# A change to a kernel

A Trainium2 kernel in Tile. Each change is traced through the code before it is run; then its result is given, and at the end why.

## The inputs

From the reference program:

~~~python
D_MODEL = 1024
BATCH = 1
SEQ = 512
DEPTH = 2
N_MIXERS = 2
N_GLA = (DEPTH + 1) // 2
N_MLA = DEPTH // 2
EPS = 1e-6
GLA_HEADS = 4
GLA_DK = D_MODEL // 2 // GLA_HEADS
GLA_DV = D_MODEL // GLA_HEADS
GLA_GATE_RANK = 16
GLA_TAU = 16.0
GLA_CHUNK = 64
MLA_HEADS = 8
MLA_NOPE = 128
MLA_ROPE = 64
MLA_VDIM = 128
MLA_Q_RANK = 384
MLA_KV_RANK = 256
ROPE_THETA = 10000.0
Q_BLOCK = 128
D_FF = -(-8 * D_MODEL // (3 * 256)) * 256
kernel_name = "hybrid_gla_mla_adaln_trunk"
_drawn_inputs = setup_inputs
def setup_inputs(seed: int = 0) -> dict:
    key = jax.random.key(seed)
    ks = jax.random.split(key, 24)
    D = D_MODEL
    f32 = jnp.float32
    def w(k, shape, fan_in):
        return jax.random.normal(k, shape, f32) * (fan_in ** -0.5)
    def gain(k, shape):
        return 1.0 + 0.02 * jax.random.normal(k, shape, f32)
    x = jax.random.normal(ks[0], (BATCH, SEQ, D), f32)
    c = jax.random.normal(ks[1], (BATCH, D), f32)
    offsets = jax.random.randint(ks[2], (BATCH, 1), 0, 4096, dtype=jnp.int32)
    positions = offsets + jnp.arange(SEQ, dtype=jnp.int32)[None, :]
    gla_in = 2 * GLA_HEADS * GLA_DK + 2 * GLA_HEADS * GLA_DV + GLA_GATE_RANK
    mla_in = MLA_Q_RANK + MLA_KV_RANK + MLA_ROPE
    return {
        "x": x,
        "c": c,
        "positions": positions,
        "ada_w": w(ks[3], (DEPTH, D, 6 * D), D),
        "ada_b": 0.02 * jax.random.normal(ks[4], (DEPTH, 6 * D), f32),
        "norm_mix": gain(ks[5], (DEPTH, D)),
        "norm_ffn": gain(ks[6], (DEPTH, D)),
        "gla_w_in": w(ks[7], (N_GLA, D, gla_in), D),
        "gla_w_gate": w(ks[8], (N_GLA, GLA_GATE_RANK, GLA_HEADS * GLA_DK), GLA_GATE_RANK),
        "gla_b_gate": 0.1 * jax.random.normal(ks[9], (N_GLA, GLA_HEADS * GLA_DK), f32),
        "gla_g_out": gain(ks[10], (N_GLA, GLA_DV)),
        "gla_w_out": w(ks[11], (N_GLA, GLA_HEADS * GLA_DV, D), GLA_HEADS * GLA_DV),
        "mla_w_in": w(ks[12], (N_MLA, D, mla_in), D),
        "mla_g_q": gain(ks[13], (N_MLA, MLA_Q_RANK)),
        "mla_w_q_up": w(ks[14], (N_MLA, MLA_Q_RANK, MLA_HEADS * (MLA_NOPE + MLA_ROPE)), MLA_Q_RANK),
        "mla_g_kv": gain(ks[15], (N_MLA, MLA_KV_RANK)),
        "mla_w_kv_up": w(ks[16], (N_MLA, MLA_KV_RANK, MLA_HEADS * (MLA_NOPE + MLA_VDIM)), MLA_KV_RANK),
        "mla_w_out": w(ks[17], (N_MLA, MLA_HEADS * MLA_VDIM, D), MLA_HEADS * MLA_VDIM),
        "ffn_w_in": w(ks[18], (DEPTH, D, 2 * D_FF), D),
        "ffn_w_out": w(ks[19], (DEPTH, D_FF, D), D_FF),
        "final_norm": gain(ks[20], (D,)),
    }
def setup_inputs(seed=0):
    import zlib
    import numpy as np
    out = dict(_drawn_inputs(seed))
    spreads = {}
    factors = {'norm_mix': 3.167,
     'norm_ffn': 3.002,
     'gla_g_out': 5.271,
     'mla_g_q': 8.0,
     'mla_g_kv': 8.0,
     'final_norm': 2.957}
    for name, (base, spread) in spreads.items():
        noise = np.random.default_rng([zlib.crc32(name.encode()), seed]).standard_normal(out[name].shape)
        drawn = base * np.exp(spread * noise) if base else spread * noise
        out[name] = __import__('jax').numpy.asarray(drawn.astype(out[name].dtype))
    for name, factor in factors.items():
        out[name] = (out[name] * factor).astype(out[name].dtype)
    return out
~~~

## The kernel

This version passes the check below.

~~~python
from contextlib import ExitStack
import numpy as np
import concourse.bass as bass
import concourse.tile as tile
from concourse import mybir
from concourse._compat import with_exitstack
F32 = mybir.dt.float32
F32R = mybir.dt.float32r
BF16 = mybir.dt.bfloat16
I32 = mybir.dt.int32
AF = mybir.ActivationFunctionType
ALU = mybir.AluOpType
AX = mybir.AxisListType
PSUM = bass.MemoryType.PSUM
P = 128
D = 1024
S = 512
KD = D // P
NT = S // P
EPS = 1e-6
H = 4
DK = 128
DV = 256
RANK = 16
TAU = 16.0
MH = 8
NOPE = 128
ROPE = 64
VD = 128
QR = 384
KVR = 256
DFF = 2816
NFF = DFF // P
FF_CHUNKS = ((0, 8), (8, 15), (15, 22))
LEVELS = (1, 2, 4, 8, 16, 32, 64)
C_ADAB = 0
C_NMIX = 96
C_NFFN = 112
C_FIN = 128
C_GOUT = 136
C_BG = 138
C_GQ = 142
C_GKV = 145
C_FREQ = 147
NC_COL = 148
K_ID = 0
K_CAUS = 128
NK_COL = 256
MAGIC = 12582912.0
TWO_PI = 6.283185307179586476925286766559
def _parts(bits, n):
    v, out = TWO_PI, []
    for i in range(n):
        if i == n - 1:
            out.append(float(np.float32(v)))
            break
        e = int(np.floor(np.log2(abs(v)))) + 1
        q = 2.0 ** (e - bits)
        p = np.floor(v / q) * q
        out.append(float(p))
        v -= p
    return out
@with_exitstack
def trunk(ctx: ExitStack, tc: tile.TileContext, t: dict, out: bass.AP):
    nc = tc.nc
    cst = ctx.enter_context(tc.tile_pool(name="cst", bufs=1))
    wp = ctx.enter_context(tc.tile_pool(name="wp", bufs=3))
    ap_ = ctx.enter_context(tc.tile_pool(name="ada", bufs=2))
    ring = ctx.enter_context(tc.tile_pool(name="ring", bufs=1))
    sm = ctx.enter_context(tc.tile_pool(name="sm", bufs=4))
    att = ctx.enter_context(tc.tile_pool(name="att", bufs=2))
    psm = ctx.enter_context(tc.tile_pool(name="psm", bufs=4, space=PSUM))
    psa = ctx.enter_context(tc.tile_pool(name="psa", bufs=4, space=PSUM))
    NRING = 54
    def R(name, dt=F32, cols=S):
        return ring.tile([P, cols], dt, tag="ring", name=name, bufs=NRING)
    def bank(name):
        return psm.tile([P, S], F32, tag="mm", name=name)
    def abank(name):
        return psa.tile([P, S], F32, tag="aux", name=name)
    cols = cst.tile([P, NC_COL], F32, name="cols")
    kc = cst.tile([P, NK_COL], F32, name="kc")
    lm = cst.tile([P, 7 * 64], I32, name="lm")
    cact = cst.tile([P, D], F32, name="cact")
    x = [cst.tile([P, S], F32, name=f"x{k}") for k in range(KD)]
    ident = kc[:, K_ID:K_ID + P]
    ones = cst.tile([P, 1], F32, name="ones")
    nc.vector.memset(ones, 1.0)
    identr = cst.tile([P, P], F32R, name="identr")
    causr = cst.tile([P, P], F32R, name="causr")
    nc.scalar.dma_start(out=cact, in_=t["c"].to_broadcast([P, D]))
    nc.scalar.dma_start(out=cols, in_=t["cols"])
    nc.scalar.dma_start(out=kc, in_=t["kc"])
    nc.scalar.dma_start(out=lm, in_=t["lm"])
    for k in range(KD):
        nc.sync.dma_start(out=x[k], in_=t["x"][k])
    nc.scalar.activation(out=cact, in_=cact, func=AF.Silu)
    nc.vector.tensor_copy(out=identr, in_=ident)
    nc.vector.tensor_copy(out=causr, in_=kc[:, K_CAUS:K_CAUS + P])
    mod = [[cst.tile([P, KD], F32, name=f"mod{l}_{g}") for g in range(6)] for l in range(2)]
    def ada(l, g, k):
        n = g * KD + k
        w = ap_.tile([P, D], F32, tag="adaw", name="adaw")
        nc.sync.dma_start(out=w, in_=t["ada"][l * 48 + n])
        junk = ap_.tile([P, D], BF16, tag="junk", name="junk", bufs=1)
        m = mod[l][g][:, k:k + 1]
        acc = sm.tile([P, 1], F32, tag="adac", name="adac")
        nc.vector.scalar_tensor_tensor(out=junk, in0=w, scalar=1.0, in1=cact,
                                       op0=ALU.mult, op1=ALU.mult, accum_out=acc)
        nc.vector.tensor_tensor(out=m, in0=acc, in1=cols[:, C_ADAB + l * 48 + n:C_ADAB + l * 48 + n + 1],
                                op=ALU.add)
    gs_t = [[cst.tile([P, KD], F32, name=f"gs{l}_{j}") for j in range(2)] for l in range(2)]
    def gain(l, j, k):
        base = (C_NMIX if j == 0 else C_NFFN) + l * KD + k
        nc.vector.scalar_tensor_tensor(out=gs_t[l][j][:, k:k + 1], in0=mod[l][1 + 3 * j][:, k:k + 1],
                                       scalar=1.0, in1=cols[:, base:base + 1],
                                       op0=ALU.add, op1=ALU.mult)
    last = {}
    def wunit(src, n=1024, home=None):
        raw = wp.tile([P, 1024], F32, tag="raw", name="raw")
        nc.sync.dma_start(out=raw[:, :n], in_=src)
        if home is None:
            wh = wp.tile([P, 1024], F32R, tag="wh", name="wh")
            wl = wp.tile([P, 1024], F32R, tag="wl", name="wl")
        else:
            wh, wl = home
        nc.scalar.copy(out=wh[:, :n], in_=raw[:, :n])
        ins = nc.vector.tensor_tensor(out=wl[:, :n], in0=raw[:, :n], in1=wh[:, :n].bitcast(F32), op=ALU.subtract)
        last["w"] = ins.ins
        return wh, wl
    def mm3(ps, a, b, start, stop):
        (ah, al), (bh, bl) = a, b
        nc.tensor.matmul(ps, lhsT=ah, rhs=bh, start=start, stop=False)
        nc.tensor.matmul(ps, lhsT=ah, rhs=bl, start=False, stop=False)
        nc.tensor.matmul(ps, lhsT=al, rhs=bh, start=False, stop=stop)
    def sl(pair, *idx):
        return pair[0][idx], pair[1][idx]
    FULL = slice(0, S)
    HALVES = (slice(0, S // 2), slice(S // 2, S))
    def proj(ps, w, rhs, wk0=0, c=FULL):
        n = len(rhs)
        for k in range(n):
            wc = slice((wk0 + k) * P, (wk0 + k + 1) * P)
            mm3(ps[:, c], sl(w, slice(None), wc), sl(rhs[k], slice(None), c), k == 0, k == n - 1)
    def split(src, name, hi_scale=None):
        hi = R(name + "h", F32R)
        lo = R(name + "l", F32R)
        nc.scalar.copy(out=hi, in_=src)
        nc.vector.tensor_tensor(out=lo, in0=src, in1=hi.bitcast(F32), op=ALU.subtract)
        return hi, lo
    def rsqrt_small(y, v, n):
        y0 = sm.tile([P, n], I32, tag="rs_y", name="rs_y")
        nc.vector.tensor_scalar(out=y0, in0=v.bitcast(I32), scalar1=-0.5, scalar2=float(0x5F3759DF),
                                op0=ALU.mult, op1=ALU.add)
        cur = y0.bitcast(F32)
        for it in range(3):
            a = sm.tile([P, n], F32, tag="rs_a", name="rs_a")
            b = sm.tile([P, n], F32, tag="rs_b", name="rs_b")
            nc.vector.tensor_tensor(out=a, in0=cur, in1=cur, op=ALU.mult)
            nc.vector.scalar_tensor_tensor(out=b, in0=a, scalar=-0.5, in1=v, op0=ALU.mult, op1=ALU.mult)
            o = y if it == 2 else sm.tile([P, n], F32, tag="rs_o", name="rs_o")
            ins = nc.vector.scalar_tensor_tensor(out=o, in0=b, scalar=1.5, in1=cur, op0=ALU.add, op1=ALU.mult)
            cur = o
        last["rs"] = ins.ins
    def rstd_stats(acc, width, name, c=FULL):
        n = (c.stop - c.start) // P
        with tc.high_priority():
            st = abank(name + "_st")
            for i in range(n):
                nc.tensor.matmul(st[:, i:i + 1], lhsT=acc[:, c.start + i * P:c.start + (i + 1) * P], rhs=ones,
                                 start=(i == 0), stop=(i == n - 1))
            v = sm.tile([P, n], F32, tag="rs_v", name="rs_v")
            nc.vector.tensor_scalar(out=v, in0=st[:, :n], scalar1=1.0 / width, scalar2=EPS,
                                    op0=ALU.mult, op1=ALU.add)
            y = sm.tile([P, n], F32, tag="rs_f", name="rs_f")
            rsqrt_small(y, v, n)
        return y
    def rstd_spread(y, r, name, c=FULL):
        n = (c.stop - c.start) // P
        with tc.high_priority():
            bc = abank(name + "_bc")
            for i in range(n):
                nc.tensor.matmul(bc[:, i * P:(i + 1) * P], lhsT=y[:, i:i + 1].to_broadcast([P, P]), rhs=ident,
                                 start=(i == 0), stop=(i == n - 1))
            nc.scalar.copy(out=r[:, c], in_=bc[:, :n * P])
    def rstd_bcast(acc, width, name):
        r = R(name + "_r")
        rstd_spread(rstd_stats(acc, width, name), r, name)
        return r
    class SumSq:
        def __init__(self):
            self.acc = R("acc")
            self.begun = set()
        def add(self, src, c=FULL):
            if all(i in self.begun for i in range(c.start, c.stop, P)):
                sq = R("sq")
                nc.scalar.activation(out=sq[:, c], in_=src, func=AF.Square)
                nc.vector.tensor_tensor(out=self.acc[:, c], in0=self.acc[:, c], in1=sq[:, c], op=ALU.add)
            else:
                nc.scalar.activation(out=self.acc[:, c], in_=src, func=AF.Square)
                self.begun |= set(range(c.start, c.stop, P))
    def modulated(hk, k, l, j, rstd, c=FULL):
        hi, lo = hk
        u = R("u")
        nc.vector.scalar_tensor_tensor(out=u[:, c], in0=x[k][:, c], scalar=gs_t[l][j][:, k:k + 1], in1=rstd[:, c],
                                       op0=ALU.mult, op1=ALU.mult)
        sh = mod[l][3 * j][:, k:k + 1]
        nc.scalar.activation(out=hi[:, c], in_=u[:, c], func=AF.Identity, bias=sh)
        nc.vector.scalar_tensor_tensor(out=lo[:, c], in0=u[:, c], scalar=sh, in1=hi[:, c].bitcast(F32),
                                       op0=ALU.add, op1=ALU.subtract)
    def h_tiles():
        return [(R("hh", F32R), R("hl", F32R)) for _ in range(KD)]
    def residual(ps, k, l, j, ss, c=FULL):
        ins = nc.vector.scalar_tensor_tensor(out=x[k][:, c], in0=ps[:, c], scalar=mod[l][2 + 3 * j][:, k:k + 1],
                                             in1=x[k][:, c], op0=ALU.mult, op1=ALU.add)
        if ss is not None:
            ss.add(x[k][:, c], c)
        return ins
    def att_tiles():
        return (att.tile([P, 1664], F32R, tag="ah", name="ah"), att.tile([P, 1664], F32R, tag="al", name="al"))
    def att_split(dst, view, src, pview=lambda a: a):
        hi, lo = view(dst[0]), view(dst[1])
        nc.scalar.copy(out=hi, in_=pview(src))
        nc.vector.tensor_tensor(out=lo, in0=pview(src), in1=hi.bitcast(F32), op=ALU.subtract)
    NH = 3
    def out_proj(src, rhs, l, j, nk=KD):
        for n in range(KD):
            w = wunit(src[n], nk * P)
            ps = bank("op")
            proj(ps, w, rhs)
            residual(ps, n, l, j, None)
    def boundary(src, rhs, l, j, nk, name, also=None, grp=None, gl_=None, gj=None, take=None):
        ss = SumSq()
        A, B = HALVES
        nf = KD - NH
        for n in range(nf):
            w = wunit(src[n], nk * P)
            ps = bank("op")
            proj(ps, w, rhs)
            ins = residual(ps, n, l, j, ss)
            if also is not None:
                with tc.issue_after(ins.ins):
                    also(n)
                    if n >= 2:
                        also(n + 3)
        gw = []
        if grp is not None:
            gw = [wunit(grp[u], home=att_tiles()) for u in range(2)]
        ws = [wunit(src[n], nk * P) for n in range(nf, KD)]
        rstd = R("rstd")
        h = h_tiles() if grp is not None else None
        def half(n, c, cut_=None):
            ps = bank("op") if c is A else abank("op")
            for k in range(nk):
                wc = slice(k * P, (k + 1) * P)
                mm3(ps[:, c], sl(ws[n - nf], slice(None), wc), sl(rhs[k], slice(None), c), k == 0, k == nk - 1)
                if cut_ is not None and k == 2:
                    cut_()
            residual(ps, n, l, j, ss, c)
        def group(c, ps, ks):
            for k in ks:
                modulated(h[k], k, gl_, gj, rstd, c)
                for i in range(4):
                    wc = slice((k % 2) * S + i * P, (k % 2) * S + (i + 1) * P)
                    mm3(ps[i][:, c], sl(gw[k // 2], slice(None), wc), sl(h[k], slice(None), c),
                        k == 0, k == KD - 1)
        with tc.manual_schedule(engines={mybir.EngineType.PE}):
            for n in range(nf, KD):
                half(n, A)
            half(nf, B)
            ya = rstd_stats(ss.acc, D, name, A)
            half(nf + 1, B)
            half(nf + 2, B, lambda: rstd_spread(ya, rstd, name, A))
            if grp is None:
                yb = rstd_stats(ss.acc, D, name, B)
                rstd_spread(yb, rstd, name, B)
                return rstd
            with tc.issue_after(last["rs"]):
                gw += [wunit(grp[u]) for u in range(2, 4)]
                pa = [bank("fg") for _ in range(4)]
                group(A, pa, range(0, 2))
                yb = rstd_stats(ss.acc, D, name, B)
                group(A, pa, range(2, 6))
                rstd_spread(yb, rstd, name, B)
                group(A, pa, range(6, 8))
                pb = [abank("fg") for _ in range(4)]
                group(B, pb, range(0, 8))
            take(A, pa)
            take(B, pb)
        return h
    ss = SumSq()
    for k in range(KD):
        ss.add(x[k])
    rstd = rstd_bcast(ss.acc, D, "n0")
    h = h_tiles()
    pko = [bank(f"ko{i}") for i in range(4)] + [abank(f"ko{i}") for i in range(4, 6)]
    for k in range(KD):
        ada(0, 1, k)
        ada(0, 0, k)
        gain(0, 0, k)
        w = wunit(t["gla_ko"][k], 6 * P)
        modulated(h[k], k, 0, 0, rstd)
        for i in range(6):
            mm3(pko[i], sl(w, slice(None), slice(i * P, (i + 1) * P)), h[k], k == 0, k == KD - 1)
    wg = R("wg")
    nc.sync.dma_start(out=wg[:RANK], in_=t["wg"])
    wgh, wgl = R("wgh", F32R), R("wgl", F32R)
    nc.scalar.copy(out=wgh[:RANK], in_=wg[:RANK])
    nc.vector.tensor_tensor(out=wgl[:RANK], in0=wg[:RANK], in1=wgh[:RANK].bitcast(F32), op=ALU.subtract)
    gh, gl = R("glrh", F32R), R("glrl", F32R)
    nc.scalar.copy(out=gh[:RANK], in_=pko[0][:RANK])
    nc.vector.tensor_tensor(out=gl[:RANK], in0=pko[0][:RANK], in1=gh[:RANK].bitcast(F32), op=ALU.subtract)
    qk = {}
    def take(nm, hd, ps):
        r = R(nm)
        if nm == "q":
            nc.scalar.mul(r, ps, DK ** -0.5)
        else:
            nc.scalar.copy(out=r, in_=ps)
        qk[(nm, hd)] = r
    heads = {}
    def log_gate(hd):
        ps = abank("gate")
        c = slice(hd * DK, (hd + 1) * DK)
        mm3(ps, (wgh[:RANK, c], wgl[:RANK, c]), (gh[:RANK], gl[:RANK]), True, True)
        b = cols[:, C_BG + hd:C_BG + hd + 1]
        a = R("lga")
        nc.scalar.activation(out=a, in_=ps, func=AF.Abs, bias=b)
        nc.scalar.activation(out=a, in_=a, func=AF.Exp, scale=-1.0)
        nc.scalar.activation(out=a, in_=a, func=AF.Ln, bias=1.0)
        la = R("la")
        nc.vector.tensor_scalar(out=la, in0=ps, scalar1=b, scalar2=0.0, op0=ALU.add, op1=ALU.min)
        nc.vector.tensor_tensor(out=la, in0=la, in1=a, op=ALU.subtract)
        e1 = R("e1")
        nc.scalar.activation(out=e1, in_=la, func=AF.Exp, scale=1.0 / TAU)
        tt = R("tt")
        off, prev, n = 0, la, S
        offs = {}
        while n > 2:
            n //= 2
            pv = prev.rearrange("p (a b) -> p a b", b=2)
            nc.vector.tensor_tensor(out=tt[:, off:off + n], in0=pv[:, :, 0], in1=pv[:, :, 1], op=ALU.add)
            offs[S // n] = off
            prev = tt[:, off:off + n]
            off += n
        et = R("et")
        nc.scalar.activation(out=et[:, :off], in_=tt[:, :off], func=AF.Exp, scale=1.0 / TAU)
        heads[hd] = dict(e1=e1, et=et, offs=offs)
    def head_setup(hd):
        d = heads[hd]
        qs, kr = qk[("q", hd)], qk[("k", hd)]
        dg = R("dg")
        ps = abank("lv0")
        for i in range(NT):
            c = slice(i * P, (i + 1) * P)
            nc.tensor.matmul(ps[:, c], lhsT=kr[:, c], rhs=qs[:, c], start=(i == 0), stop=(i == NT - 1))
        nc.vector.tensor_tensor(out=dg.rearrange("p (a b) -> p a b", b=P),
                                in0=ps.rearrange("p (a b) -> p a b", b=P),
                                in1=ident[:, None, :].to_broadcast([P, NT, P]), op=ALU.mult)
        qf = R("qf")
        nc.vector.tensor_tensor(out=qf, in0=qs, in1=d["e1"], op=ALU.mult)
        d.update(kr=kr, qf=qf, dg=dg)
    def level(hd, li, s):
        d = heads[hd]
        kr, qf, dg = d["kr"], d["qf"], d["dg"]
        ps = abank("lv")
        for i in range(NT):
            c = slice(i * P, (i + 1) * P)
            nc.tensor.matmul(ps[:, i * 64:(i + 1) * 64], lhsT=kr[:, c],
                             rhs=qf[:, c].rearrange("p (a b s) -> p a b s", b=2, s=s)[:, :, 1, :],
                             start=(i == 0), stop=(i == NT - 1))
        na = 64 // s
        o = dg.rearrange("p (t a b s) -> p t a b s", t=NT, b=2, s=s)[:, :, :, 1, :]
        mk = lm[:, li * 64:(li + 1) * 64]
        dd = ps[:, :256]
        if 1 < s < 64:
            mk = mk.rearrange("p (a s) -> p a s", s=s)[:, None, :, :].to_broadcast([P, NT, na, s])
            dd = dd.rearrange("p (t a s) -> p t a s", t=NT, s=s)
        else:
            o = o.rearrange("p t a s -> p t (a s)")
            mk = mk[:, None, :].to_broadcast([P, NT, 64])
            dd = dd.rearrange("p (t a) -> p t a", t=NT)
        nc.vector.copy_predicated(out=o, mask=mk, data=dd)
    def decay(hd, s):
        d = heads[hd]
        e = d["e1"] if s == 1 else d["et"][:, d["offs"][s]:d["offs"][s] + S // s]
        na = S // (2 * s)
        ev = e.rearrange("p (a b) -> p a b", b=2)
        qv = d["qf"].rearrange("p (a b s) -> p a b s", b=2, s=s)[:, :, 1, :]
        kv = d["kr"].rearrange("p (a b s) -> p a b s", b=2, s=s)[:, :, 0, :]
        nc.vector.tensor_tensor(out=qv, in0=qv, in1=ev[:, :, 0:1].to_broadcast([P, na, s]), op=ALU.mult)
        nc.vector.tensor_tensor(out=kv, in0=kv, in1=ev[:, :, 1:2].to_broadcast([P, na, s]), op=ALU.mult)
    def scores(hd):
        d = heads[hd]
        kr, qf = d["kr"], d["qf"]
        pa = abank("od_a")
        pb = abank("od_b")
        c = [slice(i * P, (i + 1) * P) for i in range(NT)]
        nc.tensor.matmul(pa[:, 0:P], lhsT=kr[:, c[0]], rhs=qf[:, c[1]], start=True, stop=False)
        nc.tensor.matmul(pa[:, P:2 * P], lhsT=kr[:, c[2]], rhs=qf[:, c[3]], start=False, stop=True)
        decay(hd, 128)
        nc.tensor.matmul(pb[:, 0:256], lhsT=kr[:, c[0]], rhs=qf[:, 256:512], start=True, stop=False)
        nc.tensor.matmul(pb[:, 256:512], lhsT=kr[:, c[1]], rhs=qf[:, 256:512], start=False, stop=True)
        a = att_tiles()
        at4 = lambda x, o, n, step, cnt: bass.AP(x.tensor, x.offset + o, [list(x.ap[0]), [step, cnt], [1, n]])
        two = lambda w: (lambda x: x.rearrange("p (a b) -> p a b", b=w))
        att_split(a, lambda x: at4(x, 0, P, S, 4), d["dg"], two(P))
        att_split(a, lambda x: at4(x, P, P, 2 * S, 2), pa[:, :256], two(P))
        att_split(a, lambda x: at4(x, 256, 256, 384, 2), pb, two(256))
        d["a"] = a
    def att_pv(po, v, vc, a):
        for j in range(NT):
            n = S - j * P
            mm3(po[:, j * P:], sl(v[j], slice(None), vc), sl(a, slice(None), slice(j * S, j * S + n)),
                j == 0, j == NT - 1)
    vt = {}
    def v_units(g):
        pv = [bank(f"v{i}") for i in range(NT)]
        for u in range(4):
            w = wunit(t["gla_v"][g * 4 + u])
            for kk in range(2):
                k = 2 * u + kk
                for i in range(NT):
                    mm3(pv[i], sl(h[k], slice(None), slice(i * P, (i + 1) * P)),
                        sl(w, slice(None), slice(kk * S, (kk + 1) * S)), k == 0, k == KD - 1)
            if u == 3:
                for i in range(NT):
                    vt[(g, i)] = split(pv[i], "v")
            yield
    def pv_head(hd):
        d = heads[hd]
        g, hh = divmod(hd, 2)
        ssq = SumSq()
        o = []
        for dv in range(2):
            ps = abank("pv")
            att_pv(ps, [vt[(g, j)] for j in range(NT)], slice(hh * DV + dv * P, hh * DV + (dv + 1) * P), d["a"])
            ot = R("o")
            nc.scalar.copy(out=ot, in_=ps)
            ssq.add(ot)
            o.append(ot)
        return o, rstd_bcast(ssq.acc, DV, "no")
    oh = {}
    sr = {}
    def r_tile(n):
        w = wunit(t["gla_r"][n])
        ps = bank("r")
        proj(ps, w, h)
        sr[n] = R("sr")
        nc.scalar.activation(out=sr[n], in_=ps, func=AF.Silu)
    def o_out(hd, o, rs):
        for dv in range(2):
            u = R("ou")
            nc.vector.scalar_tensor_tensor(out=u, in0=o[dv], scalar=cols[:, C_GOUT + dv:C_GOUT + dv + 1],
                                           in1=rs, op0=ALU.mult, op1=ALU.mult)
            last["o"] = nc.vector.tensor_tensor(out=u, in0=u, in1=sr[hd * 2 + dv], op=ALU.mult)
            oh[hd * 2 + dv] = split(u, "oh")
    def qk_rest(i):
        nm, hd = (("k", 2), ("q", 3), ("k", 3))[i]
        w = wunit(t["gla_qk"][i])
        ps = bank("qk")
        proj(ps, w, h)
        take(nm, hd, ps)
    take("q", 0, pko[1])
    take("k", 0, pko[2])
    log_gate(0)
    take("q", 1, pko[3])
    take("k", 1, pko[4])
    log_gate(1)
    take("q", 2, pko[5])
    head_setup(0)
    head_setup(1)
    qk_rest(0)
    log_gate(2)
    log_gate(3)
    head_setup(2)
    qk_rest(1)
    qk_rest(2)
    head_setup(3)
    fill = v_units(0)
    for li, s in enumerate(LEVELS):
        for hd in range(H):
            level(hd, li, s)
            decay(hd, s)
        next(fill, None)
    for _ in fill:
        pass
    scores(0)
    scores(1)
    fill = v_units(1)
    next(fill)
    r0 = pv_head(0)
    next(fill)
    r1 = pv_head(1)
    next(fill)
    next(fill)
    scores(2)
    r_tile(0)
    r_tile(1)
    o_out(0, *r0)
    scores(3)
    r_tile(2)
    r_tile(3)
    o_out(1, *r1)
    r2 = pv_head(2)
    r_tile(4)
    r_tile(5)
    o_out(2, *r2)
    r3 = pv_head(3)
    with tc.issue_after(last["o"].ins):
        for k in range(KD):
            ada(0, 2, k)
    r_tile(6)
    r_tile(7)
    o_out(3, *r3)
    oh = [oh[i] for i in range(KD)]
    pend_ada = [(0, 5, k) for k in range(KD)] + [(1, g, k) for g in (1, 0, 2, 4, 3, 5) for k in range(KD)]
    def more_ada(n):
        for _ in range(min(n, len(pend_ada))):
            l, g, k = pend_ada.pop(0)
            ada(l, g, k)
            if g in (1, 4):
                gain(l, g // 3, k)
    def also(n):
        ada(0, 4, n)
        ada(0, 3, n)
        gain(0, 1, n)
    rot = {}
    def rotary():
        pos = R("pos", I32)
        nc.sync.dma_start(out=pos, in_=t["pos"].to_broadcast([P, S]))
        ang = R("ang")
        nc.vector.tensor_copy(out=ang, in_=pos)
        nc.vector.tensor_scalar(out=ang, in0=ang, scalar1=cols[:, C_FREQ:C_FREQ + 1], scalar2=None, op0=ALU.mult)
        kk_ = R("kk")
        def reduce_by(magic, parts):
            nc.vector.tensor_scalar(out=kk_, in0=ang, scalar1=1.0 / TWO_PI, scalar2=magic, op0=ALU.mult, op1=ALU.add)
            nc.vector.tensor_scalar(out=kk_, in0=kk_, scalar1=-magic, scalar2=None, op0=ALU.add)
            for p in parts:
                nc.vector.scalar_tensor_tensor(out=ang, in0=kk_, scalar=-p, in1=ang, op0=ALU.mult, op1=ALU.add)
        reduce_by(MAGIC * 4096.0, _parts(7, 7))
        reduce_by(MAGIC, _parts(11, 4))
        PI = TWO_PI / 2
        nc.vector.tensor_scalar(out=ang, in0=ang, scalar1=3.1415925, scalar2=-3.1415925, op0=ALU.min, op1=ALU.max)
        sin, cos = R("sin"), R("cos")
        nc.scalar.activation(out=sin, in_=ang, func=AF.Sin)
        nc.scalar.activation(out=ang, in_=ang, func=AF.Abs)
        nc.vector.tensor_scalar(out=ang, in0=ang, scalar1=-1.0, scalar2=PI / 2, op0=ALU.mult, op1=ALU.add)
        nc.scalar.activation(out=cos, in_=ang, func=AF.Sin)
        rot["sin"], rot["cos"] = sin, cos
    def ffn(l, prev):
        act = {}
        def glu(i, pg, pu, c=FULL):
            if i not in act:
                act[i] = R("acth", F32R), R("actl", F32R)
            hi, lo = act[i]
            sg = R("sg")
            nc.scalar.activation(out=sg[:, c], in_=pg[:, c], func=AF.Silu)
            ins = nc.vector.tensor_tensor(out=sg[:, c], in0=sg[:, c], in1=pu[:, c], op=ALU.mult)
            nc.scalar.copy(out=hi[:, c], in_=sg[:, c])
            nc.vector.tensor_tensor(out=lo[:, c], in0=sg[:, c], in1=hi[:, c].bitcast(F32), op=ALU.subtract)
            return ins
        def take(c, ps):
            glu(0, ps[0], ps[1], c)
            glu(1, ps[2], ps[3], c)
        h = prev(grp=t["ffn_s"][l * 4:(l + 1) * 4], gl_=l, gj=1, take=take)
        for ci, (a, b) in enumerate(FF_CHUNKS):
            for i in range(max(a, 2), b):
                pr = []
                for gu in range(2):
                    w = wunit(t["ffn_in"][l * 40 + (i - 2) * 2 + gu])
                    ps = bank("f")
                    proj(ps, w, h)
                    pr.append(ps)
                ins = glu(i, *pr)
                if l == 0:
                    with tc.issue_after(ins.ins):
                        more_ada(3)
                        if i == 16:
                            rotary()
            src, rhs = t[f"ffn_o{ci}"][l * KD:(l + 1) * KD], [act[i] for i in range(a, b)]
            if ci < 2:
                out_proj(src, rhs, l, 1, nk=b - a)
        return lambda **kw: boundary(src, rhs, l, 1, b - a, f"nf{l}", **kw)
    nxt = ffn(0, lambda **kw: boundary(t["gla_wo"], oh, 0, 0, KD, "nm0", also=also, **kw))
    kvraw = [R("kvraw") for _ in range(2)]
    kraw = R("kraw")
    cqraw = [R("cqraw") for _ in range(3)]
    def take_c(c, ps):
        for r, p_ in zip(kvraw + [kraw, cqraw[0]], ps):
            nc.scalar.copy(out=r[:, c], in_=p_[:, c])
    h = nxt(grp=t["mla_in"], gl_=1, gj=0, take=take_c)
    def latent(raw, gcol, width, name):
        s2 = SumSq()
        for r in raw:
            s2.add(r)
        rs = rstd_bcast(s2.acc, width, name)
        o = []
        for i, r in enumerate(raw):
            nc.vector.scalar_tensor_tensor(out=r, in0=r, scalar=gcol[:, i:i + 1], in1=rs,
                                           op0=ALU.mult, op1=ALU.mult)
            o.append(split(r, name))
        return o
    ckv = latent(kvraw, cols[:, C_GKV:C_GKV + 2], KVR, "ckv")
    for i in range(2):
        w = wunit(t["mla_in2"][i])
        ps = bank("cq")
        proj(ps, w, h)
        nc.scalar.copy(out=cqraw[1 + i], in_=ps)
    sin, cos = rot["sin"], rot["cos"]
    krb = R("krb")
    HP = P // 2
    nc.vector.tensor_tensor(out=krb[:HP], in0=kraw[HP:], in1=sin[HP:], op=ALU.mult)
    nc.vector.tensor_tensor(out=krb[HP:], in0=kraw[:HP], in1=sin[:HP], op=ALU.mult)
    nc.vector.tensor_tensor(out=kraw, in0=kraw, in1=cos, op=ALU.mult)
    nc.vector.tensor_tensor(out=kraw[:HP], in0=kraw[:HP], in1=krb[:HP], op=ALU.subtract)
    nc.vector.tensor_tensor(out=kraw[HP:], in0=kraw[HP:], in1=krb[HP:], op=ALU.add)
    krh, krl = split(kraw, "krp")
    mv = {}
    def v_half(half):
        w = wunit(t["mla_v"][half])
        for i in range(NT):
            ps = abank("mv")
            for k in range(2):
                mm3(ps, sl(ckv[k], slice(None), slice(i * P, (i + 1) * P)),
                    sl(w, slice(None), slice(k * S, (k + 1) * S)), k == 0, k == 1)
            mv[(half, i)] = split(ps, "mv")
    oh2 = []
    qn, kn = {}, {}
    def kn_proj(half):
        w = wunit(t["mla_kn"][half])
        for hd in range(4 * half, 4 * half + 4):
            pk = bank("pk")
            proj(pk, w, ckv, wk0=2 * (hd % 4))
            kn[hd] = split(pk, "kn")
    v_half(0)
    kn_proj(0)
    gq = cst.tile([P, 3], F32, name="gq")
    nc.vector.tensor_scalar(out=gq, in0=cols[:, C_GQ:C_GQ + 3], scalar1=(NOPE + ROPE) ** -0.5, scalar2=None,
                            op0=ALU.mult)
    cq = latent(cqraw, gq, QR, "cq")
    qstack = {}
    def rope_group(g):
        pr = []
        for i in range(2):
            w = wunit(t["mla_qr"][g * 2 + i], 3 * P)
            ps = bank("qr")
            proj(ps, w, cq)
            pr.append(ps)
        r1, r2, tmp = R("r1"), R("r2"), R("tmp")
        nc.vector.tensor_tensor(out=r1, in0=pr[0], in1=cos, op=ALU.mult)
        nc.vector.tensor_tensor(out=tmp, in0=pr[1], in1=sin, op=ALU.mult)
        nc.vector.tensor_tensor(out=r1, in0=r1, in1=tmp, op=ALU.subtract)
        tmp = R("tmp")
        nc.vector.tensor_tensor(out=r2, in0=pr[0], in1=sin, op=ALU.mult)
        nc.vector.tensor_tensor(out=tmp, in0=pr[1], in1=cos, op=ALU.mult)
        nc.vector.tensor_tensor(out=r2, in0=r2, in1=tmp, op=ALU.add)
        s1 = split(r1, "r1s")
        s2 = split(r2, "r2s")
        for j in range(4):
            st = R("qst", F32R)
            rows = slice(j * 32, (j + 1) * 32)
            for n, src in enumerate((s1[0], s1[1], s2[0], s2[1])):
                nc.gpsimd.dma_start(out=st[n * 32:(n + 1) * 32], in_=src[rows])
            qstack[g * 4 + j] = st
    def qn_proj(hd):
        w = wunit(t["mla_qn"][hd], 3 * P)
        pq = bank("pq")
        proj(pq, w, cq)
        qn[hd] = split(pq, "qn")
    def mla_head(hd):
        q, k_ = qn.pop(hd), kn.pop(hd)
        st = qstack.pop(hd)
        ptile = []
        for qt in range(NT):
            n = (qt + 1) * P
            qc = slice(qt * P, (qt + 1) * P)
            ps = bank("sc")
            mm3(ps[:, :n], sl(q, slice(None), qc), (k_[0][:, :n], k_[1][:, :n]), True, False)
            nc.tensor.matmul(ps[:, :n], lhsT=st[:, qc], rhs=krh[:, :n], start=False, stop=False)
            nc.tensor.matmul(ps[:, :n], lhsT=st[:, qc], rhs=krl[:, :n], start=False, stop=False)
            nc.tensor.matmul(ps[:, n - P:n], lhsT=identr, rhs=causr, start=False, stop=True)
            mx = sm.tile([P, 1], F32, tag="mx", name="mx")
            nc.vector.tensor_reduce(out=mx, in_=ps[:, :n], axis=AX.X, op=ALU.max, negate=True)
            p = R("p")
            sum_ = sm.tile([P, 1], F32, tag="sum", name="sum")
            nc.scalar.activation(out=p[:, :n], in_=ps[:, :n], func=AF.Exp, bias=mx, accum_out=sum_)
            inv = sm.tile([P, 1], F32, tag="inv", name="inv")
            nc.vector.reciprocal(out=inv, in_=sum_)
            nc.vector.tensor_scalar(out=p[:, :n], in0=p[:, :n], scalar1=inv, scalar2=None, op0=ALU.mult)
            ptile.append(p)
        a = att_tiles()
        for j in range(NT):
            tp = abank("tp")
            for qt in range(j, NT):
                nc.tensor.transpose(out=tp[:, (qt - j) * P:(qt - j + 1) * P], in_=ptile[qt][:, j * P:(j + 1) * P],
                                    identity=ident)
            n = S - j * P
            att_split(a, lambda x: x[:, j * S:j * S + n], tp[:, :n])
        po = abank("po")
        half, hh = divmod(hd, 4)
        att_pv(po, [mv[(half, j)] for j in range(NT)], slice(hh * VD, (hh + 1) * VD), a)
        oh2.append(split(po, "oh2"))
    rope_group(0)
    qn_proj(0)
    qn_proj(1)
    for hd in range(MH):
        if hd + 2 < MH:
            qn_proj(hd + 2)
        if hd == 2:
            rope_group(1)
        if hd == 3:
            v_half(1)
            kn_proj(1)
        mla_head(hd)
    nxt = ffn(1, lambda **kw: boundary(t["mla_wo"], oh2, 1, 0, KD, "nm1", **kw))
    rstd = nxt()
    for c in HALVES:
        for k in range(KD):
            y = R("y")
            nc.vector.scalar_tensor_tensor(out=y[:, c], in0=x[k][:, c], scalar=cols[:, C_FIN + k:C_FIN + k + 1],
                                           in1=rstd[:, c], op0=ALU.mult, op1=ALU.mult)
            nc.sync.dma_start(out=out[k][:, c], in_=y[:, c])
def _pack(inp):
    f = lambda n: np.ascontiguousarray(np.asarray(inp[n]))
    d = {}
    def kouter(cols_list):
        w = np.concatenate(cols_list, axis=1)
        return np.ascontiguousarray(w.reshape(w.shape[0] // P, P, w.shape[1]))
    def outer(w):
        K, N = w.shape
        return np.ascontiguousarray(
            w.reshape(K // P, P, N // P, P).transpose(2, 1, 0, 3).reshape(N // P, P, K))
    def pairs(w):
        K, N = w.shape
        return np.ascontiguousarray(
            w.reshape(K // 256, 2, P, N).transpose(0, 2, 1, 3).reshape(K // 256, P, 2 * N))
    d["x"] = np.ascontiguousarray(f("x")[0].T.reshape(KD, P, S))
    d["c"] = f("c").reshape(1, D)
    d["pos"] = f("positions").reshape(1, S)
    aw = f("ada_w")
    d["ada"] = np.ascontiguousarray(aw.transpose(0, 2, 1).reshape(96, P, D))
    colv = np.zeros((P, NC_COL), np.float32)
    def put(base, v):
        v = np.asarray(v).reshape(-1, P).T
        colv[:, base:base + v.shape[1]] = v
    put(C_ADAB, f("ada_b"))
    put(C_NMIX, f("norm_mix"))
    put(C_NFFN, f("norm_ffn"))
    put(C_FIN, f("final_norm"))
    put(C_GOUT, f("gla_g_out"))
    put(C_BG, f("gla_b_gate"))
    put(C_GQ, f("mla_g_q"))
    put(C_GKV, f("mla_g_kv"))
    inv_freq = (10000.0 ** (-np.arange(0, ROPE, 2) / ROPE)).astype(np.float32)
    put(C_FREQ, np.tile(inv_freq, 4))
    d["cols"] = colv
    kcv = np.zeros((P, NK_COL), np.float32)
    kcv[:, K_ID:K_ID + P] = np.eye(P, dtype=np.float32)
    kcv[:, K_CAUS:K_CAUS + P] = np.where(np.arange(P)[None, :] > np.arange(P)[:, None], np.float32(-1e30), 0)
    d["kc"] = kcv
    j = np.arange(P)[:, None]
    lms = []
    for s in LEVELS:
        a = np.arange(64)[None, :] // s
        lms.append(((j // (2 * s) == a) & ((j // s) % 2 == 0)).astype(np.int32))
    d["lm"] = np.ascontiguousarray(np.concatenate(lms, axis=1))
    gw = f("gla_w_in")[0]
    q, k, v, r, glr = np.split(gw, [H * DK, 2 * H * DK, 2 * H * DK + H * DV, 2 * H * DK + 2 * H * DV], axis=1)
    glr = np.concatenate([glr, np.zeros((D, P - RANK), np.float32)], axis=1)
    hc = lambda w, i: w[:, i * DK:(i + 1) * DK]
    d["gla_ko"] = kouter([glr, hc(q, 0), hc(k, 0), hc(q, 1), hc(k, 1), hc(q, 2)])
    d["gla_qk"] = outer(np.concatenate([hc(k, 2), hc(q, 3), hc(k, 3)], axis=1))
    d["gla_v"] = np.concatenate([pairs(v[:, :512]), pairs(v[:, 512:])])
    d["gla_r"] = outer(r)
    d["wg"] = f("gla_w_gate")[0]
    d["gla_wo"] = outer(f("gla_w_out")[0])
    fi = f("ffn_w_in")
    fo = f("ffn_w_out")
    s_, u_, o_ = [], [], [[], [], []]
    for l in range(2):
        g_, up = fi[l][:, :DFF], fi[l][:, DFF:]
        s_.append(pairs(np.concatenate([g_[:, :P], up[:, :P], g_[:, P:2 * P], up[:, P:2 * P]], axis=1)))
        both = np.stack([outer(g_), outer(up)], axis=1)[2:]
        u_.append(both.reshape(40, P, D))
        for ci, (a, b) in enumerate(FF_CHUNKS):
            o_[ci].append(outer(fo[l][a * P:b * P]))
    d["ffn_s"] = np.concatenate(s_)
    d["ffn_in"] = np.concatenate(u_)
    for ci in range(3):
        d[f"ffn_o{ci}"] = np.concatenate(o_[ci])
    mw = f("mla_w_in")[0]
    cq, ckv, kr = np.split(mw, [QR, QR + KVR], axis=1)
    k1, k2 = kr[:, 0::2], kr[:, 1::2]
    d["mla_in"] = pairs(np.concatenate([ckv, k1, k1, k2, k2, cq[:, :P]], axis=1))
    d["mla_in2"] = outer(np.ascontiguousarray(cq[:, P:]))
    qu = f("mla_w_q_up")[0].reshape(QR, MH, NOPE + ROPE)
    kvu = f("mla_w_kv_up")[0].reshape(KVR, MH, NOPE + VD)
    d["mla_qn"] = outer(np.ascontiguousarray(qu[:, :, :NOPE]).reshape(QR, MH * NOPE))
    knw = outer(np.ascontiguousarray(kvu[:, :, :NOPE]).reshape(KVR, MH * NOPE))
    d["mla_kn"] = knw.reshape(2, 4, P, KVR).transpose(0, 2, 1, 3).reshape(2, P, 4 * KVR)
    rope = qu[:, :, NOPE:]
    tl = []
    for g in range(2):
        for e in range(2):
            tl.append(rope[:, g * 4:(g + 1) * 4, e::2].reshape(QR, P))
    d["mla_qr"] = outer(np.concatenate(tl, axis=1))
    vv = np.ascontiguousarray(kvu[:, :, NOPE:]).reshape(KVR, MH * VD)
    d["mla_v"] = np.concatenate([pairs(vv[:, :512]), pairs(vv[:, 512:])])
    d["mla_wo"] = outer(f("mla_w_out")[0])
    return {n: np.ascontiguousarray(a) for n, a in d.items()}
def kernel(**inputs):
    import concourse.bacc as bacc
    from concourse.bass_utils import run_bass_kernel_spmd
    arrays = _pack(inputs)
    nc = bacc.Bacc("TRN2", target_bir_lowering=False, num_devices=1)
    aps = {n: nc.dram_tensor(f"in_{n}", a.shape, mybir.dt.from_np(a.dtype), kind="ExternalInput").ap()
           for n, a in arrays.items()}
    out = nc.dram_tensor("out", (KD, P, S), F32, kind="ExternalOutput").ap()
    with tile.TileContext(nc) as tc:
        trunk(tc, aps, out)
    r = run_bass_kernel_spmd(nc, [{f"in_{n}": a for n, a in arrays.items()}], core_ids=[0])
    return np.ascontiguousarray(r.results[0]["out"].reshape(D, S).T).reshape(1, S, D)
~~~

## The check

Each version is built for the chip and then run in the instruction-level simulator with its race detector on. The run must end, and the outputs must be finite and agree with the reference within bounds. A version can fail by a data race, a semaphore race, a deadlock, NaN or inf, wrong values, a read of memory that it has not written, or a refusal by the build. The simulator fills memory that was never written with NaN and refuses most reads of bytes that still belong to an earlier tile. Tile gives a tile its slot at its first write; tiles of one tag take their slots in the order in which the code first writes them, while other ready work may be reordered; a deadlock over slots is found when the kernel is built.

## Change 1, to the kernel above

~~~diff
--- before.py
+++ after.py
@@ -293,14 +293,15 @@
         ss.add(x[k])
     rstd = rstd_bcast(ss.acc, D, "n0")
     h = h_tiles()
-    pko = [bank(f"ko{i}") for i in range(4)] + [abank(f"ko{i}") for i in range(4, 6)]
+    pko = [bank(f"ko{i}") for i in range(4)] + [abank(f"ko{i}") for i in range(4, 8)]
     for k in range(KD):
-        ada(0, 1, k)
-        ada(0, 0, k)
-        gain(0, 0, k)
-        w = wunit(t["gla_ko"][k], 6 * P)
+        with tc.issue_after(last["rs"]):
+            ada(0, 1, k)
+            ada(0, 0, k)
+            gain(0, 0, k)
+            w = wunit(t["gla_ko"][k])
         modulated(h[k], k, 0, 0, rstd)
-        for i in range(6):
+        for i in range(8):
             mm3(pko[i], sl(w, slice(None), slice(i * P, (i + 1) * P)), h[k], k == 0, k == KD - 1)
     wg = R("wg")
     nc.sync.dma_start(out=wg[:RANK], in_=t["wg"])
@@ -455,27 +456,24 @@
                                            in1=rs, op0=ALU.mult, op1=ALU.mult)
             last["o"] = nc.vector.tensor_tensor(out=u, in0=u, in1=sr[hd * 2 + dv], op=ALU.mult)
             oh[hd * 2 + dv] = split(u, "oh")
-    def qk_rest(i):
-        nm, hd = (("k", 2), ("q", 3), ("k", 3))[i]
-        w = wunit(t["gla_qk"][i])
-        ps = bank("qk")
-        proj(ps, w, h)
-        take(nm, hd, ps)
+    w = wunit(t["gla_qk"][0])
     take("q", 0, pko[1])
     take("k", 0, pko[2])
+    take("k", 1, pko[4])
+    take("q", 2, pko[5])
     log_gate(0)
     take("q", 1, pko[3])
-    take("k", 1, pko[4])
+    take("k", 2, pko[6])
+    take("q", 3, pko[7])
     log_gate(1)
-    take("q", 2, pko[5])
     head_setup(0)
+    ps = bank("qk")
+    proj(ps, w, h)
+    take("k", 3, ps)
+    log_gate(2)
     head_setup(1)
-    qk_rest(0)
-    log_gate(2)
     log_gate(3)
     head_setup(2)
-    qk_rest(1)
-    qk_rest(2)
     head_setup(3)
     fill = v_units(0)
     for li, s in enumerate(LEVELS):
@@ -630,7 +628,7 @@
     def kn_proj(half):
         w = wunit(t["mla_kn"][half])
         for hd in range(4 * half, 4 * half + 4):
-            pk = bank("pk")
+            pk = abank("pk")
             proj(pk, w, ckv, wk0=2 * (hd % 4))
             kn[hd] = split(pk, "kn")
     v_half(0)
@@ -644,7 +642,7 @@
         pr = []
         for i in range(2):
             w = wunit(t["mla_qr"][g * 2 + i], 3 * P)
-            ps = bank("qr")
+            ps = abank("qr")
             proj(ps, w, cq)
             pr.append(ps)
         r1, r2, tmp = R("r1"), R("r2"), R("tmp")
@@ -665,13 +663,13 @@
             qstack[g * 4 + j] = st
     def qn_proj(hd):
         w = wunit(t["mla_qn"][hd], 3 * P)
-        pq = bank("pq")
+        pq = abank("pq")
         proj(pq, w, cq)
         qn[hd] = split(pq, "qn")
-    def mla_head(hd):
+    def scores2(hd):
         q, k_ = qn.pop(hd), kn.pop(hd)
         st = qstack.pop(hd)
-        ptile = []
+        pt = []
         for qt in range(NT):
             n = (qt + 1) * P
             qc = slice(qt * P, (qt + 1) * P)
@@ -688,31 +686,43 @@
             inv = sm.tile([P, 1], F32, tag="inv", name="inv")
             nc.vector.reciprocal(out=inv, in_=sum_)
             nc.vector.tensor_scalar(out=p[:, :n], in0=p[:, :n], scalar1=inv, scalar2=None, op0=ALU.mult)
-            ptile.append(p)
+            pt.append(p)
+        prob[hd] = pt
+    def transpose2(hd):
+        pt = prob.pop(hd)
         a = att_tiles()
         for j in range(NT):
             tp = abank("tp")
             for qt in range(j, NT):
-                nc.tensor.transpose(out=tp[:, (qt - j) * P:(qt - j + 1) * P], in_=ptile[qt][:, j * P:(j + 1) * P],
+                nc.tensor.transpose(out=tp[:, (qt - j) * P:(qt - j + 1) * P], in_=pt[qt][:, j * P:(j + 1) * P],
                                     identity=ident)
             n = S - j * P
             att_split(a, lambda x: x[:, j * S:j * S + n], tp[:, :n])
+        atts[hd] = a
+    def pv2(hd):
         po = abank("po")
         half, hh = divmod(hd, 4)
-        att_pv(po, [mv[(half, j)] for j in range(NT)], slice(hh * VD, (hh + 1) * VD), a)
+        att_pv(po, [mv[(half, j)] for j in range(NT)], slice(hh * VD, (hh + 1) * VD), atts.pop(hd))
         oh2.append(split(po, "oh2"))
-    rope_group(0)
-    qn_proj(0)
-    qn_proj(1)
-    for hd in range(MH):
-        if hd + 2 < MH:
-            qn_proj(hd + 2)
-        if hd == 2:
-            rope_group(1)
-        if hd == 3:
-            v_half(1)
-            kn_proj(1)
-        mla_head(hd)
+    prob, atts = {}, {}
+    with tc.manual_schedule(engines={mybir.EngineType.PE}):
+        rope_group(0)
+        qn_proj(0)
+        qn_proj(1)
+        scores2(0)
+        for hd in range(MH):
+            if hd == 2:
+                v_half(1)
+            if hd == 3:
+                kn_proj(1)
+            if hd + 1 < MH:
+                scores2(hd + 1)
+            transpose2(hd)
+            if hd + 2 < MH:
+                qn_proj(hd + 2)
+            if hd == 1:
+                rope_group(1)
+            pv2(hd)
     nxt = ffn(1, lambda **kw: boundary(t["mla_wo"], oh2, 1, 0, KD, "nm1", **kw))
     rstd = nxt()
     for c in HALVES:
@@ -769,8 +779,8 @@
     q, k, v, r, glr = np.split(gw, [H * DK, 2 * H * DK, 2 * H * DK + H * DV, 2 * H * DK + 2 * H * DV], axis=1)
     glr = np.concatenate([glr, np.zeros((D, P - RANK), np.float32)], axis=1)
     hc = lambda w, i: w[:, i * DK:(i + 1) * DK]
-    d["gla_ko"] = kouter([glr, hc(q, 0), hc(k, 0), hc(q, 1), hc(k, 1), hc(q, 2)])
-    d["gla_qk"] = outer(np.concatenate([hc(k, 2), hc(q, 3), hc(k, 3)], axis=1))
+    d["gla_ko"] = kouter([glr, hc(q, 0), hc(k, 0), hc(q, 1), hc(k, 1), hc(q, 2), hc(k, 2), hc(q, 3)])
+    d["gla_qk"] = outer(np.ascontiguousarray(hc(k, 3)))
     d["gla_v"] = np.concatenate([pairs(v[:, :512]), pairs(v[:, 512:])])
     d["gla_r"] = outer(r)
     d["wg"] = f("gla_w_gate")[0]
~~~

### Trace

1. Hunks, in order.
 - Hunk 1: `pko` grows from 6 to 8 PSUM tiles (4 in tag "mm", 4 in tag "aux"). `ada`, `gain` and `wunit` go under `tc.issue_after(last["rs"])`. The weight unit is now 1024 columns wide.
 - Hunk 2: `qk_rest` goes. One weight unit and one `bank("qk")` remain, for k3, and the takes, gates and head setups are reordered.
 - Hunks 3 to 5: `kn_proj`, `rope_group` and `qn_proj` move from tag "mm" to tag "aux".
 - Hunk 6: `mla_head` becomes `scores2`, `transpose2` and `pv2`, with dicts `prob` and `atts`. A new loop pipelines them with PE in `manual_schedule`.
 - Hunk 7: `_pack` widens `gla_ko` and shrinks `gla_qk`.

2. Packing. `kouter` joins eight blocks of 128 columns, giving [8, 128, 1024], and `wunit(t["gla_ko"][k])` copies n=1024. The last slice is i=7, columns 896:1024, inside the tile. The blocks are 0 glr, 1 q0, 2 k0, 3 q1, 4 k1, 5 q2, 6 k2, 7 q3. The takes read 1 q0, 2 k0, 4 k1, 5 q2, 3 q1, 6 k2, 7 q3. `outer(hc(k,3))` has K=1024 and N=128, so it is [1,128,1024], and `take("k", 3, ps)` matches. All eight (name, head) keys are filled before their `head_setup`: q0 and k0 before setup 0, and k3 before setup 3. Names and data agree.

3. Does the new `issue_after` create a cycle? `last["rs"]` is the final VectorE instruction of `rsqrt_small` for "n0", set by `rstd_bcast(ss.acc, D, "n0")` just above. The block's VectorE work (`ada`, `gain`, the low-part subtraction) is traced later. The n0 statistics read `ss.acc`, built from `x` alone, and touch neither `mod`, `gs_t` nor `raw`. Edges run from the earlier instruction to later ones only. `last["rs"]` is not rewritten inside the loop. `modulated` stays outside the block and reads `gs_t` and `mod[0][0]`, whose column k was written just before it. No cycle.

4. PSUM, first part. Tag "aux" has 4 slots. n0 takes two (`_st`, `_bc`). pko[4] and pko[5] take the two unused slots, and pko[6] and pko[7] take those two after their readers. Those readers, the `tensor_scalar` of `_st` and the copy of `_bc` into rstd, precede any `modulated` and need no pko. All eight banks are then full until k=7. Accumulation is one group per bank: `mm3(..., k == 0, k == KD - 1)` starts each bank once. The Trainium skill's page on PSUM says a start clears the bits of its own bank only, so interleaving eight groups in eight banks is safe.

5. Who frees a slot for the first `abank("gate")`? Before `log_gate(0)` the code does `take("k", 1, pko[4])` and `take("q", 2, pko[5])`. Gate 0 also reads `gh` and `gl`, made from pko[0] before it. Gate 1 has the other freed slot, and `take` of pko[6] and pko[7] precedes it. `head_setup(0)`'s "lv0" then finds a free slot, as every later aux tile does, each being consumed before the fourth after it. `bank("qk")` reuses the slot of one of pko[0] to pko[3]: pko[0] is read by the two `gh`/`gl` instructions, the others by takes ahead of it. Closed without a stall.

6. Is `w` from `wunit(t["gla_qk"][0])` overwritten before `proj(ps, w, h)`? The tag "wh" has 3 slots and no other `wunit` stands between. `take`, `log_gate` and `head_setup` have local `ps` and no assignment to the outer `w`. It is not.

7. Ring count, GLA part, 54 slots. At `log_gate(3)` the live tiles are h 16, wgh/wgl/gh/gl 4, the k tiles 4, q2 and q3 2, e1 and et for three heads 6, dg and qf for two heads 4. That is 36, and its five tiles make 41. There is room. During the level loop h 16, kr/qf/dg/e1/et 20 and v 8 are the same as before.

8. Ring count, MLA part. Before the loop: krh/krl 2, sin/cos 2, ckv 4, cq 6, mv half 0 8, kn 8, giving 30. `rope_group(0)` leaves 4 more and q0, q1 make 38. Each `scores2` adds 4 p tiles and, after its last score matmul, drops q 2, k 2 and st 1.
 - After `scores2(0)`: 37. Trip hd=0: scores 1 gives 36, transpose 0 frees 4 (32), q2 34, `oh2` 36.
 - Trip hd=1: scores 2 gives 35, transpose 31, q3 33. `rope_group(1)` rises by at most about ten and ends at 35 (four qst in, sin/cos out). `oh2` makes 37.
 - Trip hd=2: `v_half(1)` 45; `scores2(3)` peaks at 48 before q, k, st go, then 44; transpose 40, q4 42, `oh2` 44.
 - Trip hd=3: `kn_proj(1)` reaches 50 with three heads split. The fourth projection is the last reader of ckv, so 46, then 48. `scores2(4)` peaks at 51, then 47; transpose 43, q5 45, `oh2` 47, and mv half 0 drops to 39.
 - The last trips only shrink: hd=7 has no scores and no q.
 The peak is 51 against 54, so code order always has a free slot.

9. Does each read find its producer? `scores2(4)` at hd=3 pops kn[4] (`kn_proj(1)` just before), qn[4] (trip 2) and qstack[4] (`rope_group(1)` in trip 1). `scores2(3)` uses kn[3] of half 0 and qstack[3] of group 0. `scores2(7)` at hd=6 uses qn[7] from trip 5. `pv2(4)` reads mv[(1, j)] from trip 2. `transpose2(hd)` pops `prob[hd]`, filled one trip earlier; `scores2(0)` fills prob[0]. `prob` and `atts` are assigned before the first call. `oh2` is appended in head order 0 to 7, as `boundary` indexes it.

10. `att_tiles` has 2 slots per tag. `transpose2(hd)` takes one and `pv2(hd)` ends it in the same trip, before the next. The slices read are those written: for j=0..3, j*512 with length 512-128j, ending at 1664. No unwritten bytes are read.

11. Can the fixed PE order lock? Tag "aux" now carries v_half, kn, qr, pq, tp and po. The largest number open at once in code order is two, in `rope_group` (`pr`), whose readers are VectorE instructions needing ring tiles only. "sc" alone uses "mm". In `scores2`, each of the four banks is read by `tensor_reduce` and the Exp activation, which need sm slots (4 deep, dead within the same qt). The weight units are loaded and consumed in the same order as their projections. PE waits only for things earlier in code order, so no cycle forms. Before the block, `kn_proj(0)`'s four aux tiles come ahead of the cq statistics under `high_priority`. They need ckv and a weight only, not cq.

12. New hazards on neighbours. `qn_proj` and `rope_group` stand between transposes and `pv2` on PE, in banks of their own. The skill's PSUM page names collisions per bank and quadrant for two engines. Each tile here is a full bank, and the dependencies are tracked on the tile, with slot reuse waiting for the releases. Matmul operands keep their dtypes, and all matmuls have 128 output partitions and N at most 512. The DMAs of `rope_group` still write disjoint 32-partition groups of `st`, all four before its use.

13. SBUF: no pool, tag, depth or tile width grows, since "raw"/"wh"/"wl" were already 1024 wide. `gla_qk[0]` is the only index into the shrunken tensor. Numerics: the same products and the same k order for k2 and q3, so the results stay within the former error.

14. Weighing. No fault was found. The riskiest spot is `scores2(4)` in trip 3 with its ring peak of 51, together with its new reads of kn[4] and qstack[4]. It is closed by `if hd == 3: kn_proj(1)` ahead of it, by `rope_group(1)` in trip 1, and by `NRING = 54`. The residual risk is in how the builder combines a manual PE order with slot allocation; the code order itself is feasible everywhere. The forecast is a pass.

Verdict before the run: it passes the check (chance of passing: 87 in 100).

### Result

The version passed the check.

## Why change 1 passed

A near version deadlocked:

~~~text
DeadlockException: Deadlock detected!
Tile adaw_1868 (needed by I-1869, InstDMACopy from kernel.py::104) is waiting for a slot of tag 'adaw' (without tag= or offset=, a tile's tag is its name) of pool 'ada' (bufs=2); all of that tag's slots are held by adaw_1856, adaw_1862.
Tile gate_603 (needed by I-604, InstMatmult from kernel.py::133) is waiting for a slot of tag 'aux' of pool 'psa' (bufs=4); all of that tag's slots are held by ko4_203, ko5_204, ko6_205, ko7_206.
[cut]
~~~

From that version to this one:

~~~diff
--- before.py
+++ after.py
@@ -458,16 +458,22 @@
             oh[hd * 2 + dv] = split(u, "oh")
     w = wunit(t["gla_qk"][0])
-    for i, hd in enumerate((0, 1, 2)):
-        take("q", hd, pko[1 + 2 * i])
-        take("k", hd, pko[2 + 2 * i])
-        log_gate(hd)
-        if hd == 0:
-            take("q", 3, pko[7])
-            ps = bank("qk")
-            proj(ps, w, h)
-            take("k", 3, ps)
+    take("q", 0, pko[1])
+    take("k", 0, pko[2])
+    take("k", 1, pko[4])
+    take("q", 2, pko[5])
+    log_gate(0)
+    take("q", 1, pko[3])
+    take("k", 2, pko[6])
+    take("q", 3, pko[7])
+    log_gate(1)
+    head_setup(0)
+    ps = bank("qk")
+    proj(ps, w, h)
+    take("k", 3, ps)
+    log_gate(2)
+    head_setup(1)
     log_gate(3)
-    for hd in range(H):
-        head_setup(hd)
+    head_setup(2)
+    head_setup(3)
     fill = v_units(0)
     for li, s in enumerate(LEVELS):
~~~

The place most likely to break is the first `abank("gate")`. With `range(4, 8)`, pko[4] to pko[7] fill all four slots of tag `aux`; the old kernel held only two there, leaving two free.

In the near version `log_gate(0)` comes before `take("k", 1, pko[4])` and before every other reader of an aux pko. Its message names this: `gate_603` waits while `ko4_203` to `ko7_206` hold the tag. Work may be reordered, but `take` writes a tile `R(nm)` of tag `ring`, and tiles of one tag are first written in code order. The ring tiles `lga` and `la` of `log_gate(0)` stand ahead and read the gate bank, so the takes that would free a slot wait for the gate. That ring link follows from the code and the stated slot rule; the message prints only the slot holders. The `adaw` line is likely a knock-on.

Here `take("k", 1, pko[4])` and `take("q", 2, pko[5])` precede `log_gate(0)`. Their ring tiles come first, and two aux slots become free. `take("k", 2, pko[6])` and `take("q", 3, pko[7])` then precede `log_gate(1)`, so no later gate or `head_setup` bank depends on a take behind it.

The trace in hindsight. The forecast was right. Step 5 decided it: it quoted the two takes ahead of `log_gate(0)` and counted the freed slots. It did not name the ring order that makes a late take fatal. Step 8 recounts to 30, 38, 37 and a peak of 51 against `NRING = 54`. Step 14 rated the ring peak riskiest, while the near version broke at the aux tag. Its doubt about manual PE order and slot allocation, a guess about the builder, is settled for this build by the pass; nothing about a chip is.

To carry over. When a change makes long-lived PSUM accumulators fill every slot of a tag, check that readers freeing a slot come in code before the next tile of that tag, including the order of the SBUF tiles those readers write.
